# A change to a kernel

A Trainium2 kernel in Tile. Each change is traced through the code before it is run; then its result is given, and at the end why.

## The inputs

From the reference program:

~~~python
D_MODEL = 1024
BATCH = 1
SEQ = 1024
DEPTH = 1
GRID_W = 64
CTX_LEN = 256
EPS = 1e-6
MIX_WIDTH = D_MODEL
SSD_INNER = MIX_WIDTH // 2
SSD_HEAD_DIM = 64
SSD_HEADS = SSD_INNER // SSD_HEAD_DIM
SSD_GROUPS = 2
SSD_HEADS_PER_GROUP = SSD_HEADS // SSD_GROUPS
SSD_STATE = 128
CONV_WIDTH = 5
CONV_DIM = SSD_INNER + 2 * SSD_GROUPS * SSD_STATE
CHUNK = 128
DT_MIN = 0.001
DT_MAX = 0.1
ATTN_WIDTH = MIX_WIDTH - SSD_INNER
HEAD_DIM = 64
ATTN_Q_HEADS = ATTN_WIDTH // HEAD_DIM
ATTN_KV_HEADS = 2
Q_PER_KV = ATTN_Q_HEADS // ATTN_KV_HEADS
KV_WIDTH = ATTN_KV_HEADS * HEAD_DIM
WINDOW = 128
BLOCK = 128
ROPE_BASE = 10000.0
IN_COLS = SSD_INNER + CONV_DIM + 2 * SSD_HEADS + ATTN_WIDTH + 2 * KV_WIDTH
N_GROUPS = 4
EXPERTS_PER_GROUP = 8
N_EXPERTS = N_GROUPS * EXPERTS_PER_GROUP
TOP_K = 2
EXPERT_DIM = D_MODEL // 2
MOE_BLOCK = 128
kernel_name = 'hymba_ssd_swa_hmoe_prefix_dit'
~~~

The reference program's inputs, by name, type and shape:

~~~text
x: float32 [1, 1024, 1024]
c: float32 [1, 1024]
ctx: float32 [1, 256, 1024]
c_ctx: float32 [1024]
w_ada: float32 [1, 1024, 6144]
b_ada: float32 [1, 6144]
norm1: float32 [1, 1024]
w_in: float32 [1, 1024, 2320]
conv_w: float32 [1, 5, 1024]
conv_b: float32 [1, 1024]
dt_bias: float32 [1, 2, 8]
a_log: float32 [1, 2, 8]
d_skip: float32 [1, 8]
ssd_norm: float32 [1, 512]
attn_sinks: float32 [1, 8]
w_out: float32 [1, 1024, 1024]
norm2: float32 [1, 1024]
w_group: float32 [1, 1024, 4]
b_group: float32 [1, 4]
w_expert: float32 [1, 1024, 32]
b_expert: float32 [1, 32]
w_gate: float32 [1, 32, 1024, 512]
w_up: float32 [1, 32, 1024, 512]
w_down: float32 [1, 32, 512, 1024]
norm_final: float32 [1024]
~~~

## The kernel

This version passes the check below. Parts that the changes do not touch are left out, as marked.

~~~python
from contextlib import ExitStack
import numpy as np
import concourse.bass as bass
import concourse.tile as tile
from concourse import mybir
from concourse._compat import with_exitstack
F32 = mybir.dt.float32
F32R = mybir.dt.float32r
BF = mybir.dt.bfloat16
I32 = mybir.dt.int32
AF = mybir.ActivationFunctionType
OP = mybir.AluOpType
AX = mybir.AxisListType
P = 128
D = 1024
NT = 1024
NCX = 256
NBX = NT // P
NBC = NCX // P
NB = NBX + NBC
KC = D // P
NE = 32
# ... lines 23 to 25 left out
    0, 16, 24, 40, 80, 88, 92, 108, 124, 132, 140, 176)
NV = V_WR + KC * 36
C_ID, C_SEL, C_COS, C_SIN, C_U, C_L, C_US, C_LS, C_ONE, C_BL, C_BR, C_SELB, C_IO, C_TOK = (
    0, 128, 130, 386, 642, 770, 898, 1026, 1154, 1282, 1410, 1538, 1666, 1698)
C_FIRST = C_U
# ... lines 31 to 37 stand in the diff
    c = np.zeros((P, NC), np.float32)
    i = np.arange(P)
    c[:, C_ID:C_ID + P] = np.eye(P)
    c[:, C_U:C_U + P] = i[:, None] <= i[None, :]
# ... lines 42 to 44 left out
    c[:, C_ONE:C_ONE + P] = 1.0
    c[:, C_BL:C_BL + P] = np.where(i[None, :] >= i[:, None], 0.0, -1e30)
    c[:, C_BR:C_BR + P] = np.where(i[None, :] <= i[:, None], 0.0, -1e30)
    for g in range(4):
        for j in range(2):
            c[32 * g + j, C_SEL + j] = 1.0
        c[32 * g, C_SELB:C_SELB + P] = 1.0
# ... lines 52 to 66 left out
class Pool:
    def __init__(self, tc, name, side="left"):
        self.p = tc.alloc_tile_pool(name=name, bufs=1, side=side, reuse_waits="tile")
# ... lines 70 to 75 left out
    def close(self):
        self.p.release()
class Kern:
    def __init__(self, ctx, tc, a, out, dbg=None):
# ... lines 80 to 82 left out
        self.cst = ctx.enter_context(tc.tile_pool(name="cst", bufs=1))
        self.sml = ctx.enter_context(tc.tile_pool(name="sml", bufs=4))
        self.ps = ctx.enter_context(tc.tile_pool(name="ps", bufs=1, space=bass.MemoryType.PSUM))
        self.dram = ctx.enter_context(tc.tile_pool(name="dram", bufs=1, space=bass.MemoryType.DRAM))
    def pool(self, name, side="left"):
        return Pool(self.tc, name, side)
    def bank(self, shape, name="b", tag="A"):
        n = 1
        for v in shape:
            n *= v
        assert n <= 512
        return shaped(self.ps.tile([P, 512], F32, name=name, tag=tag, bufs=2)[:, :n], shape)
    def bank2(self, name="bb"):
        return self.ps.tile([P, 1024], F32, name=name, tag="W", bufs=2)
    def load(self, out, in_, after=None, eng=None):
        i = (eng or self.nc.sync).dma_start(out=out, in_=in_)
        if after is not None:
            self.tc.add_manual_dep(i.ins, after.ins.name, mybir.DependencyInfo(mybir.DependencyClass.Sync, mybir.DependencyReason.DATA), reason="order of loads")
        return i
    def tap(self, name, src, idx=None):
        if name in self.dbg:
            dst = self.dbg[name]
            if idx is not None:
                dst = dst[idx]
            self.nc.gpsimd.dma_start(out=dst, in_=src)
    def setup(self):
        nc, a = self.nc, self.a
        self.C = self.cst.tile([P, NC], F32, name="C")
        self.V = self.cst.tile([P, NV], F32, name="V")
        nc.scalar.dma_start(out=self.V, in_=a["vecs"])
        nc.scalar.dma_start(out=self.C[:, 0:C_FIRST], in_=a["consts"][:, 0:C_FIRST])
        self.ident = self.C[:, C_ID:C_ID + P]
# ... lines 115 to 117 left out
    def setup2(self):
        self.nc.scalar.dma_start(out=self.C[:, C_FIRST:], in_=self.a["consts"][:, C_FIRST:])
        d = lambda nm, sh: self.dram.tile(sh, F32, name=nm)
        self.modd = d("modd", [4, D])
        self.zd, self.qd = d("zd", [NBX, P, 512]), d("qd", [NBX, P, 512])
        self.xd, self.bd = d("xd", [NB, P, 512]), d("bd", [NB, P, 256])
# ... lines 124 to 126 left out
        self.h2d, self.acc = d("h2d", [NT, D]), d("acc", [NT + P, D])
    def split(self, src, hi, lo, eng=None):
        self.nc.scalar.copy(hi, src)
        (eng or self.nc.vector).tensor_tensor(lo, src, hi.bitcast(F32), OP.subtract)
    def ada_lhs(self):
        nc = self.nc
        self.sT = self.cst.tile([P, KC, 32], F32, name="sT")
        nc.vector.memset(self.sT, 0.0)
        nc.scalar.activation(self.sT[:, :, 0:2], self.V[:, V_CT:V_CT + 16].rearrange("p (k c) -> p k c", c=2), AF.Silu)
    def ada_load(self, cb, t0=0, t1=4):
        w = []
        src = self.a["w_ada"].rearrange("(k p) n -> p k n", p=P)
        for t in range(t0, t1):
            wt = self.ad([2, 512], "wa", 5)
# ... lines 141 to 158 stand in the diff
        nc = self.nc
        pt = self.bank2(name="padt")[:, 0:32].rearrange("p (a b) -> p a b", a=16)
        for cb in range(4):
            w = self.ada_load(cb)
            if cb == 2:
                self.wkv = self.wslab(self.w1, "x", self.a["w_kvd"], 272, [3, 3, 2], 2, 8)
            rows = self.ada_mm(w)
            for j in range(4):
                nc.tensor.matmul(pt[:, cb * 4 + j, :], rows[:, j * P:(j + 1) * P], self.C[:, C_SEL:C_SEL + 2],
# ... lines 168 to 170 left out
        nc.vector.tensor_tensor(mod, pt, b[:, :, None].to_broadcast([P, 16, 2]), OP.add)
        self.B1 = mod[:, 0:8, :]
        self.A1 = self.cst.tile([P, 8, 2], F32, name="A1")
        n1 = self.V[:, V_N1:V_N1 + 8]
        nc.vector.scalar_tensor_tensor(self.A1, mod[:, 8:16, :], 1.0, n1[:, :, None].to_broadcast([P, 8, 2]),
# ... lines 176 to 190 stand in the diff
        return t
    def load_x(self, b, pool, tag, bufs):
        nc, a = self.nc, self.a
        t = pool([D], "xt", bufs, tag=tag)
# ... lines 195 to 197 left out
    def norm_x(self, b0, b1):
        nc = self.nc
        for b in range(b0, b1):
            if b in (0, 4):
                n = 4 if b == 0 else 3
                self.xh[b // 4] = [self.hxp([2, 512], "xnT", 16, tag="hx") for _ in range(n)]
                self.xh[b // 4] += [self.t1([2, 512], "xnT", 3, tag="u") for _ in range(4 - n)]
            if b == NBX:
                self.xc = [self.t1([4, 256], "xnT", 3, tag="u") for _ in range(2)]
            t = self.xt[b]
            jk = self.t1([D], "junk", 3, BF, tag="ust", size=2 * 512)
            st = self.sml.tile([P, 2], F32, name="xss")
            nc.scalar.activation(jk, t, AF.Square, accum_out=st[:, 0:1])
            nc.scalar.activation(st[:, 1:2], st[:, 0:1], AF.Sqrt, bias=self.eps, scale=1.0 / D)
            nc.vector.reciprocal(st[:, 1:2], st[:, 1:2])
            nc.vector.tensor_scalar(t, t, st[:, 1:2], None, op0=OP.mult)
            for h in range(2):
                ps = self.bank([4, P], name="pxT")
                for k in range(4):
                    nc.tensor.transpose(ps[:, k, :], t[:, (4 * h + k) * P:(4 * h + k + 1) * P], self.ident)
                if b < NBX:
                    hf, o = b // 4, (b % 4) * P
                    for q in range(2):
                        nc.scalar.copy(self.xh[hf][2 * h + q][:, :, o:o + P], ps[:, 2 * q:2 * q + 2, :])
                else:
                    o = (b - NBX) * P
                    nc.scalar.copy(self.xc[h][:, :, o:o + P], ps)
    def modulate(self, part):
        nc = self.nc
        def one(pool, tag, nb, f, n, k0, c):
# ... lines 228 to 231 left out
            hi, lo = (pool([n, D // n], nm, nb, F32R, tag=tag) for nm in ("hxh", "hxl"))
# ... lines 233 to 238 left out
    def hx(self, part, kc, s, n=P, o=0):
# ... lines 240 to 242 left out
    def wslab(self, pool, tag, src, n, cuts, fb, wb, after=None):
        tiles, k, m = [], 0, D
        for ck in cuts:
            f = pool([ck, n], tag + "f", fb, size=m)
            self.load(f, src[:, k:k + ck, :], after)
            hi, lo = pool([ck, n], tag + "w", wb, F32R, size=m), pool([ck, n], tag + "w", wb, F32R, size=m)
# ... lines 249 to 254 left out
    def xbc(self, ch, w):
# ... lines 256 to 260 left out
        for kc in range(KC):
            for wp, hp in ((0, 0), (0, 1), (1, 0)):
                st, sp = kc == 0 and wp + hp == 0, kc == KC - 1 and wp == 1
# ... lines 264 to 324 left out
    def rope(self, dst, src, nh, b, tmp):
        nc, C = self.nc, self.C
        cos = C[:, C_COS + b * 32:C_COS + b * 32 + 32]
        sin = C[:, C_SIN + b * 32:C_SIN + b * 32 + 32]
# ... lines 329 to 331 left out
        sb = sin[:, None, :].to_broadcast([P, nh, 32])
        cb = cos[:, None, None, :].to_broadcast([P, nh, 2, 32])
        nc.vector.tensor_tensor(t4[:, :, 0, :], s4[:, :, 1, :], sb, OP.mult)
        nc.vector.tensor_tensor(t4[:, :, 1, :], s4[:, :, 0, :], sb, OP.mult)
        nc.vector.tensor_tensor(d4, s4, cb, OP.mult)
        nc.gpsimd.tensor_tensor(d4[:, :, 0, :], d4[:, :, 0, :], t4[:, :, 0, :], OP.subtract)
        nc.gpsimd.tensor_tensor(d4[:, :, 1, :], d4[:, :, 1, :], t4[:, :, 1, :], OP.add)
    def kvdt(self, b0, b1):
        nc, V = self.nc, self.V
        w = self.wkv
        if b0 == 0:
            self.ktok = self.pk([NBX, P], "ktok")
            self.vtok = self.pk([NBX, P], "vtok")
            self.kctx = self.pk([NBC, P], "kctx")
            self.vctx = self.pk([NBC, P], "vctx")
            self.dtr = self.pk([2, NB, 8], "dtr")
        for b in range(b0, b1):
            ps = self.bank2(name="pkv")[:, 0:272]
            s, o = (b // 4, (b % 4) * P) if b < NBX else (2, (b - NBX) * P)
            for kc in range(KC):
                for hp, wp in ((0, 0), (0, 1), (1, 0)):
                    nc.tensor.matmul(ps, self.hx(hp, kc, s, P, o), w(wp, kc), start=kc == 0 and hp + wp == 0,
                                     stop=kc == KC - 1 and hp == 1)
            nc.vector.tensor_tensor(self.dtr[:, :, b, :], ps[:, 256:272].rearrange("p (d h) -> p d h", d=2),
                                    V[:, V_DTB:V_DTB + 16].rearrange("p (d h) -> p d h", d=2), OP.add)
            if b < NBX:
                tmp = self.t1([P], "ktmp", 2)
                self.rope(self.ktok[:, b, :], ps[:, 0:P], 2, b, tmp)
                nc.scalar.copy(self.vtok[:, b, :], ps[:, P:2 * P])
            else:
                nc.scalar.copy(self.kctx[:, b - NBX, :], ps[:, 0:P])
# ... lines 363 to 369 stand in the diff
            ps = self.bank([256], name="pzq")
            for kc in range(KC):
# ... lines 372 to 379 stand in the diff
                dst = self.zd
            else:
                tmp = self.zp([256], "qtmp", 1)
                self.rope(st, ps, 4, b, tmp)
                dst = self.qd
            nc.sync.dma_start(out=dst[b, :, (sl % 2) * 256:(sl % 2) * 256 + 256], in_=st)
            yield
    def rates(self):
        nc, V, C = self.nc, self.V, self.C
        n = 2 * NB * 8
        tt = self.t1([6, n], "raw", 2, size=NT + 4)
        t = lambda k: tt[:, k, :]
        x = self.dtr.rearrange("p d b h -> p (d b h)")
        e, s, s2, q = (t(k) for k in range(4))
        self.dt_t = self.pk([n], "dt")
# ... lines 395 to 407 left out
        self.dt = self.dt_t.rearrange("p (d b h) -> p d b h", d=2, b=NB)
        av = self.pk([16], "av")
        nc.scalar.activation(av, V[:, V_AL:V_AL + 16], AF.Exp)
        at = t(4)
        a4 = at.rearrange("p (d b h) -> p d b h", d=2, b=NB)
        av3 = av.rearrange("p (d h) -> p d h", d=2)
        for d in range(2):
            v.scalar_tensor_tensor(a4[:, d], self.dt[:, d], -1.0,
                                   av3[:, d, None, :].to_broadcast([P, NB, 8]), op0=OP.mult, op1=OP.mult)
        tri = (C[:, C_U:C_U + P], C[:, C_L:C_L + P])
        pr = self.bank([2, P], name="pcsT", tag="B")
        for d in range(2):
            nc.tensor.matmul(pr[0:64, d, :], a4[:, d, 0:NBX, :], tri[d], start=True, stop=True)
        csT = self.t1([2, P], "csT")[0:64]
        nc.vector.tensor_copy(csT, pr[0:64])
        self.csd = self.dram.tile([2, 64, P], F32, name="csd")
        nc.sync.dma_start(out=self.csd.rearrange("d r i -> r d i"), in_=csT)
        pc = self.bank([2, 64], name="pcs", tag="B")
        for d in range(2):
# ... lines 427 to 434 stand in the diff
        pt = self.bank([2, NB * 8], name="ptot", tag="B")
        for d in range(2):
            sm = C[:, C_LS:C_LS + P] if d == 0 else C[:, C_US:C_US + P]
            nc.tensor.matmul(pd[:, d, :], sm, at[:, d * NB * 8:(d + 1) * NB * 8], start=True, stop=True)
        nc.tensor.matmul(pt, C[:, C_ONE:C_ONE + P], at, start=True, stop=True)
        self.dts = self.pk([2, NB, 8], "dts")
        nc.scalar.activation(self.dts, pd.rearrange("p d (b h) -> p d b h", h=8), AF.Exp)
        v.tensor_tensor(self.dts, self.dts, self.dt, OP.mult)
        self.etot = self.pk([2, NB, 8], "etot")
        nc.scalar.activation(self.etot, pt.rearrange("p d (b h) -> p d b h", h=8), AF.Exp)
    def hb(self, t):
        return t[:, :, None].to_broadcast([P, 8, 64])
    def load_xb(self, b):
        x, bt = self.sp([512], "xl", 3), self.sp([256], "bl", 2)
# ... lines 449 to 451 left out
    def state(self, d, b, xb, dst, src=None):
        nc = self.nc
        x, bt = xb
        dx = self.sp([8, 64], "dx", 2)
        nc.gpsimd.tensor_tensor(dx, x.rearrange("p (h q) -> p h q", q=64), self.hb(self.dts[:, d, b, :]), OP.mult)
        ps = self.bank2(name="pst")[:, 0:512]
# ... lines 458 to 460 left out
        if src is None:
            nc.scalar.copy(dst, ps)
        else:
            t = self.sp([8, 64], "hm", 2)
            nc.vector.tensor_tensor(t, src.rearrange("p (h q) -> p h q", q=64), self.hb(self.etot[:, d, b, :]), OP.mult)
            nc.vector.tensor_tensor(dst, t.rearrange("p h q -> p (h q)"), ps, OP.add)
    def ssd_back(self):
        nc = self.nc
        new = lambda: self.sp([512], "h", 3)
# ... lines 470 to 476 left out
        yield
        for c in range(NBX, 0, -1):
# ... lines 479 to 484 left out
            yield
    def ssd_a(self, c):
        nc, C = self.nc, self.C
        v, g_ = nc.vector, nc.gpsimd
        R = []
        for d in range(2):
            r = self.sp([8, P], "R", 4)
            src = self.csd[d, c * 8:(c + 1) * 8, :].rearrange("r i -> (r i)")
            nc.sync.dma_start(out=r, in_=src[None, :].to_broadcast([P, 8 * P]).rearrange("p (r i) -> p r i", r=8))
            R.append(r)
        bc = self.sp([4, P], "bc", 2)
        nc.sync.dma_start(out=bc, in_=self.bcd[c])
        xb = self.load_xb(c)
        pb = self.bank([2, P], name="pcb", tag="B")
        for g in range(2):
            nc.tensor.matmul(pb[:, g, :], bc[:, g, :], bc[:, 2 + g, :], start=True, stop=True)
# ... lines 501 to 509 stand in the diff
        for h in range(8):
            nc.scalar.activation(M[:, h, :], cbm[:, 0, h // 4, :], AF.Copy, scale=self.dt[:, 0, c, h:h + 1])
            v.scalar_tensor_tensor(M[:, h, :], cbm[:, 1, h // 4, :], self.dt[:, 1, c, h:h + 1], M[:, h, :],
                                   op0=OP.mult, op1=OP.add)
        g_.tensor_tensor(M, M, R[0], OP.mult)
        return M, bc, xb
    def ssd_b(self, c, part):
# ... lines 517 to 519 left out
        hb = self.sp([512], "hb", 2)
        nc.sync.dma_start(out=hb, in_=self.hbd[c])
        yd = self.bank([512], name="pyd", tag="B")
# ... lines 523 to 530 left out
        yt = self.sp([2, 8, 64], "yt", 1)
        v.tensor_tensor(yt, yo.rearrange("p (d h q) -> p d h q", d=2, q=64),
                        self.ecs[:, :, c, :, None].to_broadcast([P, 2, 8, 64]), OP.mult)
        y = self.sp([8, 64], "y", 2)
# ... lines 535 to 539 left out
        if c + 1 < NBX:
            n = self.sp([512], "h", 3)
            self.state(0, c, xb, n, self.hf)
            self.hf = n
    def ssd(self):
        yield from self.ssd_back()
        part = self.ssd_a(0)
        yield
        for c in range(NBX):
            nxt = self.ssd_a(c + 1) if c + 1 < NBX else None
            yield
            self.ssd_b(c, part)
            part = nxt
            yield
    def keys(self):
# ... lines 555 to 560 stand in the diff
        nc.vector.tensor_copy(self.band, C[:, C_BL:C_BL + 2 * P].rearrange("p (a b) -> p a b", a=2))
        self.nsk = self.cst.tile([P, 8], F32, name="nsk")
        nc.vector.tensor_scalar(self.nsk, self.V[:, V_SNK:V_SNK + 8], -1.0, None, op0=OP.mult)
        for b0 in range(0, NB, 2):
            ps = self.bank([2, 2, P], name="pkT")
            for j in range(2):
# ... lines 567 to 569 left out
                nc.vector.tensor_copy(kd, src.rearrange("p (k d) -> p k d", k=2)[:, :, None, :].to_broadcast([P, 2, 2, 64]))
                for kv in range(2):
                    nc.tensor.transpose(ps[:, kv, j, :], kd[:, kv].rearrange("p a d -> p (a d)"), self.ident)
            for kv in range(2):
                if b0 < NBX:
                    hi, lo = (self.KT[kv][q][:, b0 * P:(b0 + 2) * P] for q in range(2))
                else:
                    hi, lo = self.KC[:, kv, 0, :], self.KC[:, kv, 1, :]
                p2 = ps[:, kv].rearrange("p j t -> p (j t)")
                nc.scalar.copy(hi, p2)
                nc.vector.tensor_tensor(lo, p2, hi.bitcast(F32), OP.subtract)
            yield
    def q_block(self, b):
# ... lines 583 to 586 left out
        nc.scalar.copy(qs[:, :, 0, :], q)
        nc.vector.tensor_tensor(qs[:, :, 1, :], q, qs[:, :, 0, :].bitcast(F32), OP.subtract)
        qT = ap([8, P], "qT", 2, F32R)
        qf = qs.bitcast(F32)
        for h0 in (0, 4):
            ps = self.bank([4, P], name="pqT", tag="B")
            for h in range(4):
                nc.tensor.transpose(ps[:, h, :], qf[:, h0 + h].rearrange("p a d -> p (a d)"), self.ident)
            nc.scalar.copy(qT[:, h0:h0 + 4, :], ps)
        return qT
    def scores(self, b, gp, qT):
        nc, v, ap = self.nc, self.nc.vector, self.ap
        lo, hi = max(b - 1, 0), min(b + 2, NBX)
        nl = (hi - lo) * P
        nk = NCX + nl
        o = 512 - NCX
        st = self.sml.tile([P, 4, 4], F32, name="sst")
        mx, nm, den, es = (st[:, k, :] for k in range(4))
        sk = self.nsk[:, 4 * gp:4 * gp + 4]
        pr = []
        for i in range(4):
            kv, h = i % 2, (i % 2) * 4 + 2 * gp + i // 2
            ps = self.bank2(name="psc")
            qh = qT[:, h, :]
            for p in range(2):
                nc.tensor.matmul(ps[:, o:512], qh, self.KC[:, kv, p, :], start=p == 0, stop=p == 1)
                nc.tensor.matmul(ps[:, 512:512 + nl], qh, self.KT[kv][p][:, lo * P:hi * P], start=p == 0, stop=False)
            if lo < b:
                nc.tensor.matmul(ps[:, 512:512 + P], self.identb, self.band[:, 0, :], start=False, stop=hi == b + 1)
            if hi > b + 1:
                nc.tensor.matmul(ps[:, 512 + nl - P:512 + nl], self.identb, self.band[:, 1, :], start=False, stop=True)
            v.tensor_reduce(mx[:, i:i + 1], ps[:, o:512 + nl], AX.X, OP.max)
            v.scalar_tensor_tensor(nm[:, i:i + 1], mx[:, i:i + 1], -0.125, sk[:, i:i + 1], op0=OP.mult, op1=OP.min)
            p_ = ap([NCX + 3 * P], "p", 12)
            nc.scalar.activation(p_[:, :nk], ps[:, o:512 + nl], AF.Exp, bias=nm[:, i:i + 1], scale=0.125,
                                 accum_out=den[:, i:i + 1])
            pr.append(p_)
        v.tensor_tensor(es, nm, sk, OP.subtract)
        nc.scalar.activation(es, es, AF.Exp)
        v.tensor_tensor(den, den, es, OP.add)
        v.reciprocal(den, den)
        for i in range(4):
            (v if i % 2 else nc.gpsimd).tensor_scalar(pr[i][:, :nk], pr[i][:, :nk], den[:, i:i + 1], None, op0=OP.mult)
        return pr
    def weigh(self, b, gp, pr, po):
        nc, v, ap = self.nc, self.nc.vector, self.ap
        lo, hi = max(b - 1, 0), min(b + 2, NBX)
        nkb = NBC + hi - lo
        for kb in range(nkb):
# ... lines 636 to 647 stand in the diff
    def attention(self):
        nc = self.nc
        yield from self.keys()
        units = [(b, gp) for b in range(NBX) for gp in range(2)]
        qT, pr = {}, {}
        def ahead(n):
            if n < len(units):
                b, gp = units[n]
                if gp == 0:
                    qT[b] = self.q_block(b)
                pr[b, gp] = self.scores(b, gp, qT[b])
        for n in range(AHEAD):
            ahead(n)
            yield
        for n, (b, gp) in enumerate(units):
            ahead(n + AHEAD)
            if gp == 0:
# ... lines 665 to 671 stand in the diff
    def wout_load(self):
# ... lines 673 to 679 stand in the diff
            hi, lo = self.wop([D], "woh", 8, F32R), self.wop([D], "wol", 8, F32R)
            self.split(f, hi, lo)
            self.WO.append((hi, lo))
            yield
    def out_load(self, b):
        nc = self.nc
        y, z, o = (self.oa([512], n, 2) for n in ("yl", "zl", "ol"))
# ... lines 687 to 689 left out
        self.ol[b] = y, z, o
    def out_a(self, b):
        nc, v, g_ = self.nc, self.nc.vector, self.nc.gpsimd
        y, z, o = self.ol.pop(b)
# ... lines 694 to 697 left out
        nc.scalar.activation(st[:, 1:2], st[:, 0:1], AF.Sqrt, bias=self.eps, scale=1.0 / 512)
# ... lines 699 to 701 left out
        pT = self.bank([4, P], name="pyT")
        for k in range(4):
            nc.tensor.transpose(pT[:, k, :], y[:, k * P:(k + 1) * P], self.ident)
        self.split(pT, mh[:, 0:4, :], ml[:, 0:4, :])
        self.split(o.rearrange("p (g t) -> p g t", g=4), mh[:, 4:8, :], ml[:, 4:8, :])
        return mh, ml
    def out_b(self, b, part):
        nc, v, g_ = self.nc, self.nc.vector, self.nc.gpsimd
        mh, ml = part
        xr = self.op([D], "xr", 2)
        nc.sync.dma_start(out=xr, in_=self.a["x"][b * P:(b + 1) * P, :])
        po = self.bank2(name="pout")
# ... lines 714 to 765 left out
    def first_max(self, dst_m, dst_i, src, m, n):
        v, C = self.nc.vector, self.C
# ... lines 768 to 781 left out
    def route_init(self):
# ... lines 783 to 789 left out
        self.rows = self.cst.tile([P, 2, NBX], I32, name="rows")
        self.cb = self.cst.tile([P, 2, P], BF, name="cb")
# ... lines 792 to 798 left out
    def route(self, b0, b1):
        nc, v, C = self.nc, self.nc.vector, self.C
# ... lines 801 to 811 left out
        pr = self.rt([m, 4, 8], "pr")
# ... lines 813 to 832 left out
        pk = self.bank([m, 32], name="prank", tag="B")
# ... lines 834 to 864 left out
    def overflow(self):
        nc, v, C = self.nc, self.nc.vector, self.C
# ... lines 867 to 883 left out
        le, pr = self.mp([16, NE], "rle", 2, tag="hg"), self.mp([16, NE], "rpr", 2, tag="hg")
# ... lines 885 to 895 left out
        v.tensor_scalar(ci, ci, 1.0, float(P), op0=OP.max, op1=OP.mult)
# ... lines 897 to 909 left out
    def ovf_regs(self, i):
        sl = lambda k: self.ovf[0:1, k, i:i + 1] if isinstance(i, int) else self.ovf[0:1, k, bass.ds(i, 1)]
        ev = self.nc.sync.value_load(sl(0), min_val=0, max_val=NE - 1)
        rv = self.nc.sync.value_load(sl(1), min_val=0, max_val=NE * NT - P)
        return ev, rv
    def expert_at(self, p):
        if p < FIXED:
            return p
        if p not in self.EV:
            self.EV[p] = self.nc.sync.value_load(self.ovf[0:1, 3, p:p + 1], min_val=0, max_val=NE - 1)
        return self.EV[p]
    def table_init(self):
        nc = self.nc
        self.tabt = self.dram.tile([NE * NT, 4], I32, name="tab")
# ... lines 924 to 929 left out
        t = self.t1([D], "u", 3)
# ... lines 931 to 935 left out
    def moe_bufs(self):
        nc = self.nc
        self.xe = [self.mp([D], "xe%d" % k) for k in range(2)]
        for t in self.xe:
            nc.gpsimd.memset(t, 0.0)
        self.lst = self.mp([NE + 1, 4], "lst", 1, I32)
        self.EV = {}
    def lst_load(self, b):
        if b == NE:
            rv = self.nc.sync.value_load(self.ovf[0:1, 1, 0:1], min_val=0, max_val=NE * NT - P)
            src = self.tab[bass.ds(rv, P), :]
        else:
            e = self.expert_at(b)
# ... lines 949 to 956 stand in the diff
        if part < 8:
            src = pick("w_gate" if part % 2 == 0 else "w_up").rearrange("(p k) n -> p k n", p=P)
            j = part // 2
            src = src[:, 2 * j:2 * j + 2, :].rearrange("p k n -> p (k n)")
        else:
            src = pick("w_down").rearrange("(p k) n -> p k n", p=P)[:, part - 8, :]
        nc.sync.dma_start(out=f, in_=src)
        return f
    def w_split(self, f, eng=None):
        hi, lo = self.mp([D], "wh", 4, F32R), self.mp([D], "wl", 4, F32R)
        self.split(f, hi, lo, eng)
        return hi, lo
# ... lines 969 to 973 left out
    def x_t(self, e, out=None, ps=None):
        nc = self.nc
        xv = self.xe[e % 2].rearrange("s (p k) -> s k p", k=8)
        xh, xl = out or (self.mp([8, P], "xh", 2, F32R), self.mp([8, P], "xl", 2, F32R))
        fixed = ps
        for h in range(2):
            ps = self.bank([4, P], name="pxe") if fixed is None else fixed
# ... lines 981 to 983 left out
            nc.scalar.copy(xh[:, s, :], ps)
            nc.vector.tensor_tensor(xl[:, s, :], ps, xh[:, s, :].bitcast(F32), OP.subtract)
# ... lines 986 to 1004 left out
        ps = self.bank([4, P], name="phT", tag="B") if ps is None else ps
# ... lines 1006 to 1018 left out
    def y_out(self, py, lst, y=None):
# ... lines 1020 to 1027 left out
    def schedule(self):
        st = []
        for p in range(NE):
            apart = p in (MID, MID + 1, REST, NE - 1)
# ... lines 1032 to 1045 left out
        return st + [("final",), ("hT", NE - 1)] + [("down", NE - 1, f) for f in range(4)] + [("last", NE - 1)]
    def order_of_use(self):
        o = []
        for t in self.steps:
# ... lines 1050 to 1053 left out
            elif t[0] == "rest":
                self.rest_at = len(o)
        return o
    def moe_init(self):
        self.F, self.fn, self.used, self.live = {}, 0, 0, [0, 0]
        self.steps = self.schedule()
# ... lines 1060 to 1080 stand in the diff
        X, H, T, Y, Z, G = {}, {}, {}, {}, {}, {}
        done = 0
        def x_ahead(p):
            nonlocal done
            for b in at(p):
                k = blocks.index(b)
                X[b] = self.x_t(k)
                for i in range(done, min(k + 3, NE + 1)):
                    if 4 <= i + 2 < NE + 1:
                        self.lst_load(blocks[i + 2])
                    self.gather(i, self.lst[:, blocks[i], :])
                done = min(k + 3, NE + 1)
# ... lines 1093 to 1096 left out
        self.g2 = self.mod_load(self.mp, 3, "g2")
# ... lines 1098 to 1101 left out
        for t in self.steps:
# ... lines 1103 to 1110 left out
            elif k == "act":
                for b in at(p):
                    H[b] = self.act(G.pop(b))
            elif k == "x":
                if p + 1 < NE:
# ... lines 1116 to 1137 left out
    def moe_rest(self):
        nc = self.nc
        n = nc.values_load(self.ovf[0:1, 2, 0:1], min_val=0, max_val=16)
        mp = self.mp
# ... lines 1142 to 1144 left out
        sg, hg = mp([512], "sg", 2), mp([512], "hg", 2)
        xe, self.xe = self.xe, [mp([D], "xr", 4, tag="wl")]
        nc.gpsimd.memset(self.xe[0], 0.0)
        lst = self.cst.tile([P, 4], I32, name="lst1")
        pg, py = self.bank2(name="pgu"), self.bank2(name="py")
        pt = self.bank([4, P], name="pxe")
        k = 0
        def chunk(ev, part):
            nonlocal k
            f, hi, lo = ring[k % 2]
            k += 1
            self.w_load(ev, part, f)
            self.split(f, hi, lo)
            return hi, lo
# ... lines 1159 to 1172 left out
    def norm_out(self, y):
        nc, v = self.nc, self.nc.vector
        jk = self.fp([D], "junk", 2, BF)
        st = self.sml.tile([P, 2], F32, name="xss")
        nc.scalar.activation(jk, y, AF.Square, accum_out=st[:, 0:1])
        nc.scalar.activation(st[:, 1:2], st[:, 0:1], AF.Sqrt, bias=self.eps, scale=1.0 / D)
        v.reciprocal(st[:, 1:2], st[:, 1:2])
# ... lines 1180 to 1186 stand in the diff
        self.rowsy = self.fp([D], "ya")
        nc.gpsimd.indirect_dma_start(
            out=self.rowsy, out_offset=None, in_=self.acc[:, :],
            in_offset=bass.IndirectOffsetOnAxis(ap=self.lst[:, NE - 1, 1:2], axis=0),
            bounds_check=NT + P - 1, oob_is_err=False)
        ys = [self.fp([D], "yf", 8) for _ in range(NBX)]
# ... lines 1193 to 1195 left out
    def final_rows(self, py, lst):
# ... lines 1197 to 1201 left out
        y = self.mp([D], "ye", 2)
# ... lines 1203 to 1208 left out
        for o in outw:
            self.tc.add_manual_dep(i.ins, o.ins.name, mybir.DependencyInfo(mybir.DependencyClass.Sync, mybir.DependencyReason.DATA), reason="rows written twice")
        self.fp.close()
    def emit(self):
        self.setup()
        self.pk = self.pool("pk", "right")
        self.hxp, self.w1, self.hcp = self.pool("hx", "right"), self.pool("w1", "right"), self.pool("hc", "right")
        self.ad, self.t1 = self.pool("ad"), self.pool("t1")
# ... lines 1217 to 1222 left out
        for b in range(4, NB):
# ... lines 1224 to 1230 left out
        ada = self.ada_rest()
        for b in range(4, 8):
            self.kvdt(b, b + 1)
            if b < 6:
                self.norm_x(4 + b, 5 + b)
            if b == 5:
                self.modulate(2)
            next(ada)
        self.kvdt(8, NB)
        self.table_init()
        self.rates()
        self.xbc_all(ada)
        for _ in ada:
            pass
        self.t1.close()
        self.ad.close()
        self.hcp.close()
        self.zp = self.pool("zq", "right")
# ... lines 1249 to 1279 stand in the diff
        self.out_all()
# ... lines 1281 to 1293 stand in the diff
    col = lambda v: v.reshape(-1, P).T
    row = lambda v: np.broadcast_to(v.reshape(1, -1), (P, v.size))
    v = np.zeros((P, NV), np.float32)
    v[:, V_CT:V_CT + 16] = np.stack([col(f("c")[0]), col(f("c_ctx"))], 2).reshape(P, 16)
    v[:, V_N1:V_N1 + 8] = col(g("norm1"))
    v[:, V_BADA:V_BADA + 16] = col(g("b_ada")[:2 * D])
# ... lines 1300 to 1307 left out
    wr = np.concatenate([g("w_group"), g("w_expert")], 1)
    v[:, V_WR:] = wr.reshape(KC, P, 36).transpose(1, 0, 2).reshape(P, KC * 36)
    w = g("w_in")
    z, xbc, dt, q, k, vv = np.split(w, np.cumsum([512, 1024, 16, 512, 128]), axis=1)
    kv = np.concatenate([k, vv, dt], 1)
    zq = np.concatenate([z, q], 1)
    wo = g("w_out")
    wo = np.concatenate([wo[:512].reshape(4, P, D),
                         wo[512:].reshape(2, 4, 64, D).transpose(1, 0, 2, 3).reshape(4, P, D)], 0)
    c_ = np.ascontiguousarray
    return {
        "x": f("x")[0], "ctx": f("ctx")[0], "w_ada": g("w_ada"), "b_ada": g("b_ada").reshape(1, -1),
        "vecs": v, "consts": constants(),
        "w_xbc": c_(xbc.reshape(KC, P, 8, P).transpose(2, 1, 0, 3)),
        "w_kvd": c_(kv.reshape(KC, P, 272).transpose(1, 0, 2)),
        "w_zq": c_(zq.reshape(KC, P, 4, 256).transpose(2, 1, 0, 3)),
        "w_out": c_(wo.transpose(1, 0, 2)),
        "norm2": g("norm2").reshape(1, D), "norm_final": f("norm_final").reshape(1, D),
# ... lines 1326 to 1343 left out
~~~

## The check

Each version is built for the chip and then run in the instruction-level simulator with its race detector on. The run must end, and the outputs must be finite and agree with the reference within bounds. A version can fail by a data race, a semaphore race, a deadlock, NaN or inf, wrong values, a read of memory that it has not written, or a refusal by the build. The simulator fills memory that was never written with NaN and refuses most reads of bytes that still belong to an earlier tile. Tile gives a tile its slot at its first write; tiles of one tag take their slots in the order in which the code first writes them, while other ready work may be reordered; a deadlock over slots is found when the kernel is built.

## Change 1, to the kernel above

~~~diff
--- before.py
+++ after.py
@@ -31,7 +31,9 @@
 NC = 1706
 OOB = 1 << 20
 NR, NL = 12, 13
-AHEAD, WAIT, ZS = 2, 2, (2, 100)
+R_ACT = 4
+ADA_POOL = (1, 3, 5, 7)
+AHEAD = 2
 FIXED, MID, REST = 3, 12, 13
 ON_POOL = (9, 11)
 def constants():
@@ -141,18 +143,14 @@
             self.nc.sync.dma_start(out=wt, in_=src[:, 2 * t:2 * t + 2, cb * 512:(cb + 1) * 512])
             w.append(wt)
         return w
-    def ada_mm(self, w, bias=None):
+    def ada_mm(self, w):
         nc = self.nc
         ps = self.bank([512], name="pada", tag="B")
         for kc in range(KC):
             g = kc % 4
-            if kc == 4 and bias is not None:
-                br, i = bias
-                nc.tensor.matmul(ps[0:32, :], self.C[0:8, C_ID + i:C_ID + i + 1].to_broadcast([8, 32]), br,
-                                 start=False, stop=False)
             nc.tensor.matmul(ps[32 * g:32 * g + 32, :], self.sT[:, kc, :], w[kc // 2][:, kc % 2, :],
                              start=kc < 4, stop=kc >= 4)
-        rows = self.ad([512], "arow", 2)
+        rows = self.ad([512], "arow", 3)
         nc.scalar.copy(rows, ps)
         return rows
     def ada_first(self):
@@ -176,15 +174,29 @@
                                        op0=OP.add, op1=OP.mult)
     def ada_rest(self):
         nc = self.nc
-        br = self.ad([512], "brow")[0:8, :]
-        nc.sync.dma_start(out=br, in_=self.a["b_ada"].rearrange("o (r c) -> (o r) c", c=512)[4:12, :])
-        for cb in range(4, 12):
-            rows = self.ada_mm(self.ada_load(cb), (br, cb - 4))
-            ps = self.bank([512], name="pmod", tag="B")
-            nc.tensor.matmul(ps[0:32], self.C[:, C_SELB:C_SELB + 32], rows, start=True, stop=True)
-            nc.scalar.copy(rows[0:1, :], ps[0:1, :])
-            nc.sync.dma_start(out=self.modd[(cb - 4) // 2, 512 * (cb % 2):512 * (cb % 2) + 512][None, :], in_=rows[0:1, :])
-            yield
+        br = self.ad([512], "brow")[0:64]
+        nc.gpsimd.memset(br, 0.0)
+        bias = self.a["b_ada"].rearrange("o (r j c) -> (o r) j c", c=512, j=2)[2:6]
+        for j in range(2):
+            nc.sync.dma_start(out=br[32 * j:32 * j + 4], in_=bias[:, j, :])
+        for i in range(4):
+            for j in range(2):
+                e = nc.gpsimd if (2 * i + j) in ADA_POOL else nc.vector
+                s = self.ad([512], "arow", 3)
+                for t, w in enumerate(self.ada_load(4 + 2 * i + j)):
+                    for k in range(2):
+                        c = self.sT[:, 2 * t + k, 0:1]
+                        if t + k == 0:
+                            e.tensor_scalar(s, w[:, 0, :], c, None, op0=OP.mult)
+                        else:
+                            e.scalar_tensor_tensor(s, w[:, k, :], c, s, op0=OP.mult, op1=OP.add)
+                yield
+                ps = ps if j else self.bank([512], name="pmod", tag="B")
+                nc.tensor.matmul(ps[32 * j:32 * j + 32], self.C[:, C_ONE:C_ONE + 32], s, start=True, stop=True)
+            rows = self.ad([512], "arow", 3)[0:64]
+            nc.vector.tensor_tensor(rows, ps[0:64], br, OP.add)
+            nc.sync.dma_start(out=self.modd[i].rearrange("(j c) -> j c", j=2),
+                              in_=rows.rearrange("(j r) c -> j r c", j=2)[:, i, :])
     def mod_load(self, pool, i, name):
         t = pool([D], name)
         self.nc.sync.dma_start(out=t, in_=self.modd[i][None, :].to_broadcast([P, D]))
@@ -363,7 +375,7 @@
                 nc.scalar.copy(self.vctx[:, b - NBX, :], ps[:, P:2 * P])
     def zq_w(self, sl):
         return self.wslab(self.w1, "x", self.a["w_zq"][sl], 256, [4, 4], 2, 8)
-    def zq(self, sl):
+    def zq(self, sl, after):
         nc = self.nc
         w = self.wz
         for b in range(NBX):
@@ -372,8 +384,8 @@
                 for hp, wp in ((0, 0), (0, 1), (1, 0)):
                     nc.tensor.matmul(ps, self.hx(hp, kc, b // 4, P, (b % 4) * P), w(wp, kc),
                                          start=kc == 0 and hp + wp == 0, stop=kc == KC - 1 and hp == 1)
-            if b == 0 and sl < 3:
-                self.wz = self.zq_w(sl + 1)
+            if b == 0 and after is not None:
+                self.wz = self.zq_w(after)
             st = self.zp([256], "zst", 3)
             if sl < 2:
                 nc.scalar.activation(st, ps, AF.Silu)
@@ -427,8 +439,8 @@
             nc.tensor.transpose(pc[:, d, :], csT[:, d, :], self.ident[0:64, 0:64])
         self.cs = self.pk([2, NBX, 8], "cs")
         nc.vector.tensor_copy(self.cs, pc.rearrange("p d (b h) -> p d b h", h=8))
-        self.ncs = self.dtr[:, 0, 0:NBX, :]
-        v.tensor_scalar(self.ncs, self.cs[:, 1], -1.0, None, op0=OP.mult)
+        self.ncs = self.dtr[:, :, 0:NBX, :]
+        v.tensor_scalar(self.ncs, self.cs, -1.0, None, op0=OP.mult)
         self.ecs = self.pk([2, NBX, 8], "ecs")
         nc.scalar.activation(self.ecs, self.cs, AF.Exp)
         pd = self.bank([2, NB * 8], name="pdec")
@@ -501,9 +513,11 @@
         cbm = self.sp([2, 2, P], "cbm", 2)
         for d, m in ((0, C_U), (1, C_L)):
             v.tensor_tensor(cbm[:, d], pb, C[:, None, m:m + P].to_broadcast([P, 2, P]), OP.mult)
-        v.tensor_tensor(R[0], R[0], self.cs[:, 0, c, :, None].to_broadcast([P, 8, P]), OP.subtract)
-        for h in range(8):
-            nc.scalar.activation(R[1][:, h, :], R[1][:, h, :], AF.Identity, bias=self.ncs[:, c, h:h + 1])
+        n = 8 - R_ACT
+        if n:
+            v.tensor_tensor(R[0][:, 0:n], R[0][:, 0:n], self.cs[:, 0, c, 0:n, None].to_broadcast([P, n, P]), OP.subtract)
+        for d, h in [(0, h) for h in range(n, 8)] + [(1, h) for h in range(8)]:
+            nc.scalar.activation(R[d][:, h, :], R[d][:, h, :], AF.Identity, bias=self.ncs[:, d, c, h:h + 1])
         v.tensor_tensor(R[0], R[0], R[1], OP.min)
         nc.scalar.activation(R[0], R[0], AF.Exp)
         M = R[1]
@@ -555,6 +569,9 @@
         nc, C, ap = self.nc, self.C, self.ap
         self.KT = [[ap([NT], "kT%d%d" % (i, j), 1, F32R) for j in range(2)] for i in range(2)]
         self.KC = ap([2, 2, NCX], "kcT", 1, F32R)
+        self.v = ap([NB, P], "v")
+        nc.gpsimd.tensor_copy(self.v[:, 0:NBX, :], self.vtok)
+        nc.gpsimd.tensor_copy(self.v[:, NBX:, :], self.vctx)
         self.identb = self.cst.tile([P, P], BF, name="identb")
         self.band = self.cst.tile([P, 2, P], BF, name="band")
         nc.vector.tensor_copy(self.identb, self.ident)
@@ -636,12 +653,12 @@
             pt = self.bank([2, 2, P], name="ppT")
             for i in range(4):
                 nc.tensor.transpose(pt[:, i % 2, i // 2, :], pr[i][:, kb * P:(kb + 1) * P], self.ident)
-            t = ap([2, 2, P], "pT", 10)
+            t = self.ap2([2, 2, P], "pT", 10)
             if kb % 2 == 0:
                 nc.scalar.copy(t, pt)
             else:
                 v.tensor_copy(t, pt)
-            vv = self.vctx[:, kb, :] if kb < NBC else self.vtok[:, lo + kb - NBC, :]
+            vv = self.v[:, NBX + kb if kb < NBC else lo + kb - NBC, :]
             for kv in range(2):
                 nc.tensor.matmul(po[64 * kv:64 * kv + 64, 2 * gp:2 * gp + 2, :], vv[:, 64 * kv:64 * kv + 64], t[:, kv],
                                  start=kb == 0, stop=kb == nkb - 1)
@@ -665,7 +682,7 @@
                 po = self.bank([4, P], name="po", tag="B")
             self.weigh(b, gp, pr.pop((b, gp)), po)
             if gp == 1:
-                ot = self.ap([4, P], "oT", 2)
+                ot = self.ap2([4, P], "oT", 2)
                 nc.scalar.copy(ot, po)
                 nc.sync.dma_start(out=self.od[b], in_=ot)
             yield
@@ -673,7 +690,7 @@
         nc = self.nc
         self.WO = []
         for ch in range(8):
-            f = self.wop([D], "wof", 2)
+            f = self.wof([D], "wof", 2)
             nc.sync.dma_start(out=f, in_=self.a["w_out"][:, ch, :])
             if ch < 4:
                 nc.vector.tensor_scalar(f, f, self.V[:, V_SN + ch:V_SN + ch + 1], None, op0=OP.mult)
@@ -949,8 +966,10 @@
             tv = self.tab.rearrange("(e r) c -> e r c", e=NE)[:, 0:P, :]
             src = tv[e] if isinstance(e, int) else tv[bass.ds(e, 1)].rearrange("o r c -> (o r) c")
         self.nc.sync.dma_start(out=self.lst[:, b, :], in_=src)
-    def side(self, k):
-        return 1 if k < len(self.order) - 12 and k % (NR + NL) < NR else 0
+    def side(self):
+        near = self.rest_at - 2 * NR <= self.used < self.rest_at
+        room = [NL - self.live[0] if self.fn < len(self.order) - 12 else 0, NR - 2 * near - self.live[1]]
+        return None if max(room) <= 0 else int(room[1] >= room[0])
     def w_load(self, e, part, f):
         nc, a = self.nc, self.a
         pick = lambda n: a[n][e] if isinstance(e, int) else a[n][bass.ds(e, 1)].rearrange("o d n -> (o d) n")
@@ -1060,21 +1079,21 @@
         self.order = self.order_of_use()
     def prefetch(self, k):
         while self.fn < min(k, len(self.order)):
-            s = self.side(self.fn)
-            near = self.rest_at - 2 * NR <= self.used < self.rest_at
-            if self.live[s] >= (NL, NR - 2 if near else NR)[s]:
+            s = self.side() if self.wl else 1
+            if s is None:
                 return
             p, j = self.order[self.fn]
             f = (self.wr if s else self.wl)([D], "wf", (NL, NR)[s])
-            self.F[p, j] = self.w_load(self.expert_at(p), j, f)
+            self.F[p, j] = self.w_load(self.expert_at(p), j, f), s
             self.live[s] += 1
             self.fn += 1
     def chunk(self, p, j):
         self.prefetch(len(self.order))
         assert self.order[self.used] == (p, j)
-        self.live[self.side(self.used)] -= 1
+        f, s = self.F.pop((p, j))
+        self.live[s] -= 1
         self.used += 1
-        return self.w_split(self.F.pop((p, j)), self.nc.gpsimd if j in ON_POOL and p < NE - 1 else None)
+        return self.w_split(f, self.nc.gpsimd if j in ON_POOL and p < NE - 1 else None)
     def moe(self):
         blocks = list(range(MID + 1)) + [NE] + list(range(MID + 1, NE))
         at = lambda p: [p, NE] if p == MID else [p]
@@ -1180,7 +1199,7 @@
         v.scalar_tensor_tensor(y, y, st[:, 1:2], self.nf, op0=OP.mult, op1=OP.mult)
     def final(self):
         nc = self.nc
-        self.wr.close()
+        self.wl.close()
         self.fp = self.pool("fin", "right")
         self.nf = self.fp([D], "nf")
         nc.scalar.dma_start(out=self.nf, in_=self.a["norm_final"].to_broadcast([P, D]))
@@ -1249,31 +1268,34 @@
         self.wz = self.zq_w(0)
         self.sp = self.pool("ssd")
         ssd = self.ssd()
-        for sl in range(4):
-            for b, _ in enumerate(self.zq(sl)):
-                if b % ZS[0] == 0 if sl < 2 else b % ZS[1] < ZS[1] - 1:
-                    next(ssd, None)
+        for sl, after in ((0, 2), (2, 3), (3, 1)):
+            for _ in self.zq(sl, after):
+                next(ssd, None)
+        for _ in ssd:
+            pass
+        self.sp.close()
+        self.ap = self.pool("attn")
+        att = self.attention()
+        for b, _ in enumerate(self.zq(1, None)):
+            if b < 5 + AHEAD:
+                next(att)
         self.zp.close()
         self.w1.close()
         self.hxp.close()
-        self.ap = self.pool("attn", "right")
-        att = self.attention()
-        for _ in ssd:
-            next(att)
-        self.sp.close()
-        self.wop = self.pool("wo")
-        for _ in range(WAIT):
-            next(att)
+        self.pk.close()
+        self.ap2 = self.pool("attn2")
+        self.wop, self.wof = self.pool("wo", "right"), self.pool("wof", "right")
         for _ in self.wout_load():
             next(att)
-        self.oa, self.ol = self.pool("oa"), {}
+        self.wof.close()
+        self.oa, self.ol = self.pool("oa", "right"), {}
         for n, _ in enumerate(att):
             if n < 2:
                 self.out_load(n)
+        self.ap2.close()
         self.ap.close()
-        self.pk.close()
+        self.wr, self.wl = self.pool("wr"), None
         self.op = self.pool("out")
-        self.wr = self.pool("wr", "right")
         self.moe_init()
         self.out_init()
         self.route_init()
@@ -1281,13 +1303,13 @@
         self.op.close()
         self.oa.close()
         self.wop.close()
-        self.wl, self.mp = self.pool("wl"), self.pool("moe")
+        self.wl, self.mp = self.pool("wl", "right"), self.pool("moe")
         self.prefetch(NR + NL)
         self.moe_bufs()
         self.tap("rows", self.rows.bitcast(F32))
         self.moe()
         self.mp.close()
-        self.wl.close()
+        self.wr.close()
 def prep(i):
     f = lambda n: np.ascontiguousarray(np.asarray(i[n]))
     g = lambda n: f(n)[0]
~~~

### Trace

1. Hunks, in order.
- Constants: `R_ACT`, `ADA_POOL` added; `WAIT`, `ZS` removed.
- `ada_mm`: bias matmul dropped, `arow` 2 to 3 slots.
- `ada_rest`: products on VectorE/GpSimd, ones matmul into `pmod` (tag B), `brow` as 64 partitions, two-row store to `modd`.
- `zq`: slab order 0, 2, 3, 1 through `after`.
- `rates`: `ncs` covers both directions inside `dtr`.
- `ssd_a`: four heads of R[0] go to ScalarE.
- `keys`/`weigh`/`attention`: V copied to `self.v`; `pT`, `oT` in pool `ap2`.
- `wout_load`: `wof` gets its own pool.
- `side`/`prefetch`/`chunk`: side chosen dynamically and kept in `F`.
- `final`, `emit`: pools change side and order.

2. `ada_rest` arithmetic. For cb = 4+2i+j, four tiles give 8 products. `if t + k == 0` is true only for t=0, k=0, so `s` is initialised once and seven products are added. `sT[:, 2*t+k, 0:1]` is column 0, the `c` vector; the old path selected row 32g, also column 0. The ones matmul then sums over 128 partitions, so every row of `ps[32j:32j+32]` holds the whole sum. C_ONE (1154) lies in the half that `setup2` loads, as did the old C_SELB (1538). Equal mathematically, in fp32.

3. Bias. `b_ada` seen as r=6, j=2, c=512, rows [2:6], puts row 2+i, half j at `br[32j+i]`. The memset fills the other rows, so the read of `br` over [0:64] meets no NaN. `ps[0:64]` is written by the j=0 and j=1 matmuls, with different quadrants as zero regions, so the second start clears nothing of the first. The add has one PSUM input, which the Trainium skill's PSUM page allows (at most one). The store takes partitions i and i+32: for (i=0) 0 and 32, for (i=3) 3 and 35. The step is in dim 0, where the skill's SBUF and DMA pages want partition movement for DMA; the destination is `modd[i]` as [2,512]. Right rows.

4. Does GpSimd touch PSUM here? Its operands are `s`, `w`, `sT` and `br`, all SBUF. Successive GpSimd instructions on `s` stay in the same partitions, and Tile adds the waits. Whether the builder takes `scalar_tensor_tensor` on GpSimd is not shown by another printed line; the Trainium skill does not say. A small open risk.

5. Can `ps` held over a yield deadlock tag B? Resumes: the first stops at j=0 of i=0; the second allocates `ps`, runs matmul j=0 and stops in j=1; the fourth stops with the `ps` of i=1 half filled. Then `rates` asks for `pr`, `pc`, `pt` in tag B. One slot is held and one free: `pr` is released by the copy to `csT`, `pc` by the copy to `cs`, then `pt` follows. The held `ps` needs only its second `s`, a `rows` slot (3 of `arow`) and `br`, none of which depends on `rates`. No cycle. `xbc` lines are left out, but `ps` still depends on nothing there. There are eight yields as before, and the tail runs before `ad` closes, at the latest in `for _ in ada`.

6. `zq` order. Slab 0 is loaded first; at b=0 of zq(0) `wz` becomes slab 2, while local `w` stays slab 0. Then 2 loads 3, 3 loads 1, and 1 has None. Each slab takes 4 of 8 `xw` slots, so two generations fit. q (slabs 2, 3) is stored before `q_block` exists; z slab 1 is emitted before `out_load`.

7. `ncs`. `x` over `dtr` is read for dt ahead of the write to `dtr[:, :, 0:NBX, :]`; Tile orders that reuse. Shapes are both [P,2,8,8]. In `ssd_a` n=4: VectorE subtracts cs for heads 0..3, ScalarE adds `ncs[:,0,c,h]` for 4..7 and `ncs[:,1,c,h]` for all eight in R[1]. Every element is adjusted once, sign correct, before `OP.min`.

8. Is `pk` closed too early? `ssd` is drained first, so `dt`, `cs`, `ecs`, `dts`, `etot` are finished. `keys` yields 5 times (b0 = 0,2,4,6,8), then AHEAD yields twice. zq(1) makes 8 trips and `b < 5 + AHEAD` gives 7 calls to next. The seventh stops after `ahead(1)`, so all reads of `ktok`, `kctx`, `vtok`, `vctx` are emitted before `pk.close()`. `weigh` first runs on the eighth call, after `ap2` exists.

9. `self.v`: the copies write blocks 0..7 from `vtok` and 8, 9 from `vctx`. In `weigh`, kb=0,1 read 8, 9; for b=0 local blocks start at 0, for b=7 lo=6 and kb=2,3 read 6, 7. All written, under that name.

10. Stack order of the pools. Right: pk, hx, w1, zq are closed as zq, w1, hx, pk; then wo, wof, with wof closed before oa opens. Left: sp closed, then attn, attn2, closed in reverse. Then wr and out on the left; op, oa, wop close; wl on the right, moe above wr on the left. `final` closes wl, the only printed right pool, and opens fin there; the end closes moe, then wr. Last in, first out throughout.

11. `att` counts: 5+2+16 = 23 yields; 7 in zq(1), 8 in `wout_load`, 8 left. At n=0 nine units are done, so blocks 0..3 have stored `od`; `out_load(0)` and `out_load(1)` are safe.

12. Space while attn and zq(1) coexist. Printed right side: pk about 13888 bytes, hx 16×4096 = 65536, w1 (2+8)×4096 = 40960, zq 4096. Left attn: kT 16384, kcT 4096, v 5120, p 12×2560 = 30720, qT 8192, in all 64512. Constants and small tiles come to about 12 KiB. That is about 201 KB against about 212,800 bytes, leaving near 11 KB for the unseen `kd`, `qs` and q tiles. Those have sizes near 1, 4 and 2 KiB with unseen counts; single and some mixed buffering fits, doubling all would not. The total cannot be formed. Moving `pT` and `oT` (24 KiB) into `ap2` keeps them out of this peak.

13. Weight ring. With `wl` None, `prefetch` has no limit check; but in the earlier code chunk 12 chose side 0, whose pool did not exist before `emit` made it, so unseen early calls reach at most 12 chunks, which is NR. Then `prefetch(25)` fills: with live [0,12], room is [13,0], and 13 go to wl. In the middle, `chunk` decrements the side stored in `F`, so counts match slots. Near the rest, side 1 is held to 10: among 24 uses at most 13 of the initial 25 are side 0, so enough side-1 tiles drain. Last 12: room[0] is 0, so all go to wr; wl is unneeded by `final`. When `fn == used`, both live counts are 0, so a tile always loads before `F.pop`.

14. Weighing. No race, wrong value or unwritten read was found. The riskiest new access is `weigh` reading V after `pk` closes, closed by `self.v[:, 0:NBX, :]` being copied in `keys` and by the seven calls. What remains is refusal by the build: space at step 12 and the GpSimd operation at step 4. The forecast is a pass.

Verdict before the run: it passes the check (chance of passing: 74 in 100).

### Result

The version was refused by the build.

~~~text
ValueError: I-753: Engine Pool is invalid for TensorScalarPtr instruction. Must be DVE. A scalar_tensor_tensor runs only on the Vector engine (DVE), and the compiler refuses the program. Use nc.vector.scalar_tensor_tensor
  line 1363, in kernel: tile_hymba_layer(tc, a, out)
  line 1353, in tile_hymba_layer: K.emit()
  line 1257, in emit: next(ada)
  line 192, in ada_rest: e.scalar_tensor_tensor(s, w[:, k, :], c, s, op0=OP.mult, op1=OP.add)
~~~

## Trying a fix

Step 4 named this as open. In `ada_rest`, indices 1, 3, 5 and 7 make `e` GpSimd, and `e.scalar_tensor_tensor` is the TensorScalarPtr instruction refused for Pool. Those rows need GpSimd's own multiply and add; no other printed GpSimd call has this slip.

~~~diff
--- before.py
+++ after.py
@@ -189,6 +189,9 @@
                         if t + k == 0:
                             e.tensor_scalar(s, w[:, 0, :], c, None, op0=OP.mult)
+                        elif (2 * i + j) not in ADA_POOL:
+                            e.scalar_tensor_tensor(s, w[:, k, :], c, s, op0=OP.mult, op1=OP.add)
                         else:
-                            e.scalar_tensor_tensor(s, w[:, k, :], c, s, op0=OP.mult, op1=OP.add)
+                            e.tensor_scalar(w[:, k, :], w[:, k, :], c, None, op0=OP.mult)
+                            e.tensor_tensor(s, s, w[:, k, :], OP.add)
                 yield
                 ps = ps if j else self.bank([512], name="pmod", tag="B")
~~~

GpSimd already runs `tensor_scalar` with a per-partition scalar in `scores`, and `tensor_tensor` in `rope`. The weight half is scaled in place and read nowhere else, so no tile or slot is added, and Tile orders the load, multiply and add. The sum is the same up to rounding. The refusal stopped the build inside `ada_rest`, so the tight space of step 12 is still untested and is the main remaining risk; a pass is more likely. Chance of passing: 77 in 100.

The patched version passed the check.

The pass confirms that the multiply and add pair is accepted on GpSimd and that the build had no second fault, space included; the patched version was not run on a chip. The patch cures the fault for the check and keeps the `ADA_POOL` split. It gives up the fused form there, seven products becoming two instructions each, and overwrites the weight tiles. Issuing the products of all eight column blocks from `nc.vector` would also meet the rule, without the split.

## Why change 1 failed

The rule comes from the message: a `scalar_tensor_tensor` may be issued only from the Vector engine. Before the change these products were matmuls in `ada_mm`, on TensorE, so no engine was chosen through `e` and the rule had nothing to act on. The `tensor_scalar` for the first product stood ahead of the refused line on the same engine and was accepted.

On a chip. The build refuses this version, so no program exists and nothing reaches a chip.

The trace in hindsight. Step 4 reached the deciding operation and left it open: "Whether the builder takes `scalar_tensor_tensor` on GpSimd is not shown by another printed line". It checked that the operands lie in SBUF, then rated the engine's legality "a small open risk". The printed code carried a hint: every other printed `scalar_tensor_tensor` is issued through `nc.vector` or `v`, in `ada_first`, `rates`, `ssd_a`, `scores` and `norm_out`, while printed GpSimd arithmetic is `tensor_tensor` and `tensor_scalar`. That is no proof, but it made this a new form on that engine, which deserved more weight than a pass at 74.

Step 14 ranked the `weigh` access as the riskiest, though that one was already closed by `self.v`, and only then named the GpSimd operation as a residual risk.

Step 12's other residual, space, was not reached by the first run; the patched version leaves the pools as they were and passed, so the space does suffice.

To carry over. When a change chooses the issuing engine through a variable, check each operation called through it against each engine it can take: `scalar_tensor_tensor` is legal only on the Vector engine, even where `tensor_scalar` and `tensor_tensor` are issued from GpSimd.
